# Two-layer trunk of feed-forward, state-space, attention and cross-attention blocks

A Trainium2 kernel in Tile, and a series of changes to it. Each change is traced through the code, then its result is given.

The kernel runs two layers of gated feed-forward, a mixer that joins a state-space branch and attention, cross-attention to a memory, and a second feed-forward. Weights stream through four `raw` buffers, are split into `hi` and `lo` parts, and enter three-product matmuls on TensorE that accumulate in the PSUM pools `mm` and `acc`. Evacuations and vector work are Python generators, which `Clock` resumes in modelled time between the main thread's matmuls, so the resume order fixes each engine's issue order. Tiles share slots by tag, a slot is taken at a tile's first write, and a task that must follow another yields on it. `nacc` limits the `acc` tiles in use to two.

## The inputs

The reference program's inputs, by name, type and shape:

~~~text
x: float32 [1, 256, 1024]
mem: float32 [1, 256, 1024]
rel_bias: float32 [32, 4]
ffn1_norm: float32 [2, 1024]
ffn1_w_gate: float32 [2, 1024, 2816]
ffn1_w_up: float32 [2, 1024, 2816]
ffn1_w_down: float32 [2, 2816, 1024]
mix_norm: float32 [2, 1024]
w_in: float32 [2, 1024, 2048]
ssm_lambda_re: float32 [2, 32, 64]
ssm_lambda_im: float32 [2, 32, 64]
ssm_b_re: float32 [2, 32, 64, 16]
ssm_b_im: float32 [2, 32, 64, 16]
ssm_c_re: float32 [2, 32, 16, 64]
ssm_c_im: float32 [2, 32, 16, 64]
ssm_d: float32 [2, 32, 16]
ssm_log_dt: float32 [2, 32]
ssm_w_glu: float32 [2, 512, 1024]
ssm_b_glu: float32 [2, 1024]
ssm_out_norm: float32 [2, 512]
diff_lambda_q1: float32 [2, 64]
diff_lambda_k1: float32 [2, 64]
diff_lambda_q2: float32 [2, 64]
diff_lambda_k2: float32 [2, 64]
diff_subln: float32 [2, 128]
w_out: float32 [2, 1024, 1024]
xattn_norm: float32 [2, 1024]
mem_norm: float32 [2, 1024]
xattn_wq: float32 [2, 1024, 1024]
xattn_wkv: float32 [2, 1024, 2048]
xattn_wo: float32 [2, 1024, 1024]
ffn2_norm: float32 [2, 1024]
ffn2_w_gate: float32 [2, 1024, 2816]
ffn2_w_up: float32 [2, 1024, 2816]
ffn2_w_down: float32 [2, 2816, 1024]
final_norm: float32 [1024]
~~~

## The kernel

This version passes the check below. Parts that the changes do not touch are left out, as marked.

~~~python
import heapq
import math
from contextlib import ExitStack, contextmanager
import numpy as np
import concourse.bass as bass
import concourse.tile as tile
from concourse import mybir
from concourse.masks import make_identity
F32 = mybir.dt.float32
F32R = mybir.dt.float32r
BF16 = mybir.dt.bfloat16
I32 = mybir.dt.int32
AF = mybir.ActivationFunctionType
ALU = mybir.AluOpType
AX = mybir.AxisListType
L = 2
D = 1024
T = 256
DFF = 2816
NCH = DFF // 256
EPS = 1e-6
NGAIN = 45
GOFF = {"ffn1": 0, "mix": 8, "xattn": 16, "mem": 24, "ffn2": 32, "ssm": 40, "sub": 44}
MAGIC = 12582912.0
NUM_BUCKETS = 32
MAX_DISTANCE = 128
NEG = -1.0e30
LAG = 2
N_RAW = 4
N_W = 5
N_S4 = 12
LEAD = 5.0
STEP = 1.28
MARGIN = 0.3
def rel_bucket(n):
    n = np.maximum(n, 0)
    half = NUM_BUCKETS // 2
    nf = np.maximum(n, 1).astype(np.float32)
    large = half + (
        np.log(nf / np.float32(half)) / np.float32(math.log(MAX_DISTANCE / half)) * np.float32(NUM_BUCKETS - half)
    ).astype(np.int32)
    return np.where(n < half, n, np.minimum(large, NUM_BUCKETS - 1))
# ... lines 43 to 53 left out
def stream_plan():
    plan = []
    for l in range(L):
        def ffn(nm):
            for j in range(NCH):
                for kp in range(4):
                    plan.append((nm + "_gu", l, 4 * j + kp, "A", (nm, l, 2 * kp), 4 if j == 0 else 1))
                if j >= LAG:
                    for f in range(2):
                        plan.append((nm + "_dn", l, 2 * (j - LAG) + f, "B", None, 1))
            for n in range(2 * (NCH - LAG), 2 * NCH):
                plan.append((nm + "_dn", l, n, "B", None, 2 * LAG))
        def chunk(nm, c, norm, skew):
            for kp in range(4):
                plan.append((nm, l, 4 * c + kp, "A", (norm, l, 2 * kp), skew))
        ffn("ffn1")
        for c in range(4):
            chunk("w_in", c, "mix", 4 if c == 0 else 1)
        for c in range(2):
            chunk("wkv", c, "mem", 1)
        for k in range(4):
            plan.append(("w_glu", l, k, "B", None, 4))
        for k in (4, 5, 6, 7, 0, 1, 2, 3):
            plan.append(("w_out", l, k, "B", ("ssm", l, k) if k < 4 else ("sub", l, 0), 4))
        for c in range(2):
            chunk("wq", c, "xattn", 4 if c == 0 else 1)
        for c in range(2, 4):
            chunk("wkv", c, "mem", 1)
        for k in range(8):
            plan.append(("wo", l, k, "B", None, 4))
        ffn("ffn2")
    need, at, i = [], 0.0, 0
    while i < len(plan):
        n = plan[i][5]
        need += [at + STEP * k for k in range(n)]
# ... lines 89 to 92 left out
    def __init__(self, gen, now):
        self.gen, self.t, self.done, self.waiters = gen, now, False, []
        self.pe = -1.0
class Clock:
    def __init__(self, nc):
        self.nc = nc
        self.now = 0.0
        self.busy = {"act": 0.0, "dve": 0.0, "pool": 0.0}
        self.heap = []
        self.seq = 0
        self.main = Task(None, 0.0)
        self.cur = self.main
        self.table = None
    def spawn(self, gen, at=None):
        t = Task(gen, self.now if at is None else at)
        self.push(t, t.t)
        return t
    def push(self, task, wake):
        self.seq += 1
        heapq.heappush(self.heap, (wake, self.seq, task))
# ... lines 113 to 134 left out
    def aside(self):
        t = self.cur.t
        yield
        self.cur.t = t
    def run_due(self):
        now = self.now
        while self.heap and self.heap[0][0] <= now:
            self.resume(heapq.heappop(self.heap)[2])
    def wait(self, *tasks):
        for task in tasks:
            while not task.done:
                wake, _, x = heapq.heappop(self.heap)
                self.now = max(self.now, wake)
                self.resume(x)
    def step_idle(self):
        wake, _, x = heapq.heappop(self.heap)
        self.now = max(self.now, wake)
        self.resume(x)
    def drain(self):
        while self.heap:
            wake, _, x = heapq.heappop(self.heap)
            self.now = max(self.now, wake)
            self.resume(x)
    def engine(self, e, cost):
        t = self.cur
        start = max(self.busy[e], t.t + 0.13)
        self.busy[e] = start + cost
        t.t = start + cost
    def pe(self, cost):
        t = self.cur
        if t is not self.main and t.t > t.pe:
            self.now = max(self.now, t.t + 0.13)
        self.now += cost
        t.t = t.pe = max(t.t, self.now)
def width(ap):
    n = 1
    for s in ap.shape[1:]:
        n *= s
    return n
class Vector:
    def __init__(self, clock):
        self.c, self.e = clock, clock.nc.vector
    def _run(self, name, n, rate, *a, **k):
        r = getattr(self.e, name)(*a, **k)
        self.c.engine("dve", n * rate + 0.07)
        return r
    def tensor_tensor(self, out, *a, **k):
        return self._run("tensor_tensor", width(out), 1.04e-3, out, *a, **k)
    def scalar_tensor_tensor(self, out, *a, **k):
        return self._run("scalar_tensor_tensor", width(out), 1.04e-3, out, *a, **k)
    def tensor_tensor_scan(self, out, *a, **k):
        return self._run("tensor_tensor_scan", width(out), 1.04e-3, out, *a, **k)
    def tensor_scalar(self, out, *a, **k):
        return self._run("tensor_scalar", width(out), 0.52e-3, out, *a, **k)
    def tensor_copy(self, out, *a, **k):
        return self._run("tensor_copy", width(out), 0.52e-3, out, *a, **k)
    def memset(self, out, *a, **k):
        return self._run("memset", width(out), 0.3e-3, out, *a, **k)
    def reciprocal(self, out, *a, **k):
        return self._run("reciprocal", width(out), 1.04e-3, out, *a, **k)
    def tensor_reduce(self, out, in_, **k):
        return self._run("tensor_reduce", width(in_), 1.04e-3, out, in_, **k)
class Scalar:
    def __init__(self, clock):
        self.c, self.e = clock, clock.nc.scalar
    def activation(self, out, in_, func, **k):
        r = self.e.activation(out, in_, func, **k)
        cost = width(in_) * 0.833e-3 + 0.095 + (0.093 if k.get("accum_out") is not None else 0.0)
        if func not in (AF.Copy, AF.Square) and func != self.c.table:
            self.c.table = func
            cost += 1.28
        self.c.engine("act", cost)
        return r
    def dma_start(self, *a, **k):
        r = self.e.dma_start(*a, **k)
        self.c.engine("act", 0.05)
        self.c.cur.t += 2.2
        return r
class Pool:
    def __init__(self, clock):
        self.c, self.e = clock, clock.nc.gpsimd
    def __getattr__(self, name):
        f = getattr(self.e, name)
        def g(out, *a, **k):
            r = f(out, *a, **k)
            if name == "dma_start":
                self.c.engine("pool", 1.0)
                self.c.cur.t += 2.5
            else:
                self.c.engine("pool", width(out) * 2.2e-3 + 0.2)
            return r
        return g
class Tensor:
    def __init__(self, clock):
        self.c, self.e = clock, clock.nc.tensor
    def matmul(self, out, lhsT, rhs, **k):
        r = self.e.matmul(out, lhsT, rhs, **k)
        n = width(out)
        cost = n / 2400.0 + 0.0025
        if lhsT.dtype == F32:
            cost *= 4
            if lhsT.shape[0] <= 64:
                cost /= 2
        self.c.pe(max(cost, 0.027))
        return r
    def transpose(self, out, in_, ident):
        r = self.e.transpose(out, in_, ident)
        self.c.pe(0.109)
        return r
class Trunk:
    def __init__(self, ctx, tc, io):
# ... lines 246 to 248 left out
        P = lambda name, bufs, **kw: ctx.enter_context(tc.tile_pool(name=name, bufs=bufs, **kw))
        self.const = P("const", 1)
        self.xp = P("xp", 2)
        self.rawp = P("raw", N_RAW)
        self.hip = P("hi", N_W)
        self.lop = P("lo", N_W)
        self.tab = P("tab", 1)
        self.s4 = P("s4", N_S4)
        self.zp = P("zp", 4)
        self.gp = P("gp", 2)
        self.tp5 = P("tp5", 3)
        self.jp = P("jp", 1)
        self.sm = P("sm", 4)
        self.sp1 = P("sp1", 1)
        self.acc = P("acc", 2, space=bass.MemoryType.PSUM)
        self.mm = P("mm", 2, space=bass.MemoryType.PSUM)
        self.tp = P("tp", 2, space=bass.MemoryType.PSUM)
        self.dram = P("dram", 1, space=bass.MemoryType.DRAM)
        self.plan, self.need = stream_plan()
        self.main = 0.0
        self.upos = self.nload = self.nsplit = self.nfree = 0
        self.raw, self.w = {}, {}
        self.stream = Task(None, 0.0)
        self.nacc = 0
    def s4t(self, shape, dt=F32, name="s4"):
        return self.s4.tile(shape, dt, tag="s4", name=name)
    def t5t(self, name):
        return self.tp5.tile([128, 512], F32, tag="t5", name=name)
    def small(self, n, name):
        return self.sm.tile([128, n], F32, tag=f"{name}{n}", name=name)
    def tpt(self):
        return self.tp.tile([128, 512], F32, tag="tp", name="tp")
    def mmt(self):
        return self.mm.tile([128, 512], F32, tag="mm", name="mm")
    def acct(self):
        assert self.nacc < 2
        self.nacc += 1
        return self.acc.tile([128, 2, 512], F32, tag="acc", name="acc")
    def acc_done(self):
        self.nacc -= 1
    def acc_wait(self):
        while self.nacc >= 2:
            yield self.c.now + 0.25
    def acc_main(self):
        while self.nacc >= 2:
            self.c.step_idle()
        return self.acct()
    def xt(self):
        return [self.xp.tile([128, 8, 128], F32R, tag=k, name=k) for k in ("xh", "xl")]
    def copy(self, out, in_, scale=1.0):
        self.a.activation(out, in_, AF.Copy, scale=scale)
    def split(self, hi, lo, src):
        self.a.activation(hi, src, AF.Copy)
        self.v.tensor_tensor(lo, src, hi.bitcast(F32), op=ALU.subtract)
    def rstd(self, r, ssq, n, wd):
        self.g.tensor_scalar(r, ssq, 1.0 / wd, EPS, op0=ALU.mult, op1=ALU.add)
        self.g.tensor_tensor(r, r, self.mhalf[:, 0:n], op=ALU.pow)
    def square_sum(self, src, acc):
        j = self.jp.tile([128, 1024], BF16, tag="junk", name="junk")
        self.a.activation(j[:, 0:width(src)], src, AF.Square, accum_out=acc)
    def transpose4(self, src, cols):
        p = self.tpt()
        for i, c in enumerate(cols):
            self.p.transpose(p[:, 128 * i:128 * i + 128], src[:, c:c + 128], self.ident)
        return p
    def fork(self, *gens):
        return [self.c.spawn(g, self.c.cur.t) for g in gens]
    def feed(self, least=-1):
        c = self.c
        prev, c.cur = c.cur, self.stream
        n = len(self.plan)
        while self.nsplit < 2 * n:
            u, q = divmod(self.nsplit, 2)
            if u >= self.nfree + N_W or (u > least and self.need[u] + q * STEP / 2 > self.main + LEAD):
# ... lines 323 to 328 left out
    def load_to(self, m):
        while self.nload < min(m, len(self.plan)):
            r = self.rawp.tile([128, 1024], F32, tag="raw", name="raw")
# ... lines 332 to 339 left out
    def split_unit(self, i, q):
        kind, gain = self.plan[i][3:5]
        if q == 0:
            hi = self.hip.tile([128, 1024], F32R, tag="hi", name="whi")
            lo = self.lop.tile([128, 1024], F32R, tag="lo", name="wlo")
# ... lines 345 to 369 left out
    def free_unit(self):
        self.nfree += 1
    def tick(self, ready):
        self.feed()
        self.c.run_due()
        self.c.now = max(self.c.now, ready + 0.13)
        self.main += STEP / 2
# ... lines 377 to 386 left out
    def mm_b(self, acc, xh, xl, w, first, last):
        wh, wl = w[:2]
        for n in range(2):
            self.tick(w[2 + n])
            s = slice(512 * n, 512 * n + 512)
            for p, (a, b) in enumerate(((xh, wh), (xh, wl), (xl, wh))):
                self.p.matmul(acc[:, n, :], a, b[:, s], start=first and p == 0, stop=last and p == 2)
    def project(self, name, x, evac, preps=None):
        self.c.run_due()
        ps = [self.mmt(), self.mmt()]
        out = []
        if preps is not None:
            us = []
            for t in range(2):
                self.c.wait(preps[t])
                for k in range(4):
                    if t == 0:
                        us.append(self.unit(name))
                    self.mm_a(ps[t], x[t], us[k], 2 * k, k == 0, k == 3)
                    if t == 1:
                        self.free_unit()
                out.append(self.c.spawn(evac(t, ps[t])))
        else:
            for k in range(4):
                u = self.unit(name)
                for t in range(2):
                    self.mm_a(ps[t], x[t], u, 2 * k, k == 0, k == 3)
                    if k == 3:
                        out.append(self.c.spawn(evac(t, ps[t])))
                self.free_unit()
        self.c.run_due()
        return out
    def blocks(self, name, accs, xs, n, first, last, tail=None):
        us = []
        out = []
        for t in range(2):
            for k in range(n):
                if t == 0:
                    us.append(self.unit(name))
                h, l = xs(t, k)
                self.mm_b(accs[t], h, l, us[k], first and k == 0, last and k == n - 1)
                if t == 1:
                    self.free_unit()
            if tail is not None:
                out.append(self.c.spawn(tail(t, accs[t])))
        return out
    def prep(self, t, acc, coef):
# ... lines 434 to 449 left out
        t1 = self.c.cur.t
        ssq = self.small(1, "ssq")
        self.r[t] = self.small(1, "rstd")
        self.square_sum(h, ssq)
        self.rstd(self.r[t], ssq, 1, D)
        self.rt[t] = self.c.cur.t
        self.c.cur.t = t1
        self.x[t] = x
    def final(self, t, acc, coef):
        h = self.h[t]
        for n in range(2):
            s = slice(512 * n, 512 * n + 512)
            self.v.scalar_tensor_tensor(h[:, s], acc[:, n, :], coef, h[:, s], op0=ALU.mult, op1=ALU.add)
        ssq, r = self.small(1, "ssq"), self.small(1, "rstd")
        self.square_sum(h, ssq)
        self.rstd(r, ssq, 1, D)
        yield
        o = self.s4t([128, 1024], name="fo")
        for n in range(2):
            s = slice(512 * n, 512 * n + 512)
            self.v.scalar_tensor_tensor(o[:, s], h[:, s], r, self.fn[:, s], op0=ALU.mult, op1=ALU.mult)
            self.tc.nc.sync.dma_start(self.io["out"][t * 128:t * 128 + 128, s], o[:, s])
    def ffn(self, nm, preps, tail):
        bank = {}
        gT = {}
        accs = None
        def evac(j):
            def f(t, ps):
                c = self.c
                c.cur.t = max(c.cur.t, self.rt[t])
                sg = self.gp.tile([128, 256], F32, tag="sg", name="sg")
                g = self.gp.tile([128, 256], F32, tag="g", name="g")
                self.a.activation(sg, ps[:, 0:256], AF.Silu, scale=self.r[t])
                self.v.scalar_tensor_tensor(g, ps[:, 256:512], self.r[t], sg, op0=ALU.mult, op1=ALU.mult)
                yield
                if j not in bank:
                    bank[j] = self.tpt()
                    n = 0
                else:
                    n = 1
                p = bank[j]
                for f in range(2):
                    o = f * 256 + t * 128
                    self.p.transpose(p[:, o:o + 128], g[:, f * 128:f * 128 + 128], self.ident)
                if n == 1:
                    hl = self.s4t([128, 2, 512], F32R, name="gT")
                    self.split(hl[:, 0, :], hl[:, 1, :], p)
                    gT[j] = hl
            return f
        def xs(j, f, t):
            o = f * 256 + t * 128
            return gT[j][:, 0, o:o + 128], gT[j][:, 1, o:o + 128]
        tasks = {}
        for j in range(NCH):
            tasks[j] = self.project(nm + "_gu", self.x, evac(j), preps if j == 0 else None)
            if j >= LAG:
                i = j - LAG
                self.c.wait(*tasks.pop(i))
                if accs is None:
                    accs = [self.acc_main(), self.acc_main()]
                for f in range(2):
                    u = self.unit(nm + "_dn")
                    for t in range(2):
                        self.mm_b(accs[t], *xs(i, f, t), u, i == 0 and f == 0, False)
                    self.free_unit()
        for i in range(NCH - LAG, NCH):
            self.c.wait(*tasks.pop(i))
        base = NCH - LAG
        return self.blocks(nm + "_dn", accs, lambda t, k: xs(base + k // 2, k % 2, t), 2 * LAG, False, True, tail)
    def exp_acc(self, out, x, n):
        v = self.v
        k, r, q = (self.sp1.tile([128, n], F32, tag=f"e{i}{n}", name="ex") for i in "krq")
        e = self.sp1.tile([128, n], I32, tag=f"ei{n}", name="ei")
        v.tensor_scalar(r, x, -87.0, 88.0, op0=ALU.max, op1=ALU.min)
        v.tensor_scalar(k, r, 1.4426950408889634, MAGIC, op0=ALU.mult, op1=ALU.add)
        yield
        v.tensor_scalar(k, k, -MAGIC, None, op0=ALU.add)
        v.scalar_tensor_tensor(r, k, -0.693359375, r, op0=ALU.mult, op1=ALU.add)
        yield
        v.scalar_tensor_tensor(r, k, 2.12194440e-4, r, op0=ALU.mult, op1=ALU.add)
        v.tensor_scalar(q, r, 1.0 / 5040.0, None, op0=ALU.mult)
        for c in (1.0 / 720.0, 1.0 / 120.0, 1.0 / 24.0, 1.0 / 6.0, 0.5, 1.0):
            v.scalar_tensor_tensor(q, q, c, r, op0=ALU.add, op1=ALU.mult)
            yield
        v.tensor_scalar(k, k, 127.0, 0.0, op0=ALU.add, op1=ALU.max)
        v.tensor_scalar(e, k, 8388608.0, None, op0=ALU.mult)
        yield
        v.scalar_tensor_tensor(out, q, 1.0, e.bitcast(F32), op0=ALU.add, op1=ALU.mult)
    def round_(self, out, x):
        self.v.tensor_scalar(out, x, MAGIC, None, op0=ALU.add)
        yield
        self.v.tensor_scalar(out, out, -MAGIC, None, op0=ALU.add)
        yield
    def ssm_tables(self, l, tb):
        v, a, g, io = self.v, self.a, self.g, self.io
        t16 = lambda nm: self.sp1.tile([128, 16], F32, tag="p_" + nm, name=nm)
# ... lines 546 to 555 left out
        p = self.sp1.tile([128, 3, 16], F32, tag="sp", name="sp")
# ... lines 557 to 562 left out
        dc = self.sp1.tile([128, 16], F32, tag="dc", name="dc")
# ... lines 564 to 592 left out
        cs_t = self.tab.tile([128, 2, 1024], F32, tag="tC", name="rot")
        d_t = self.tab.tile([128, 2, 1024], F32, tag="tD", name="dt")
# ... lines 595 to 616 left out
        pw = self.sp1.tile([128, 2, 16, 5], F32, tag="pw", name="pw")
# ... lines 618 to 625 left out
        pr = self.sp1.tile([128, 2, 16, 4], F32, tag="pr", name="pr")
# ... lines 627 to 629 left out
        f = self.sp1.tile([128, 2, 16], F32, tag="fz", name="fz")
# ... lines 631 to 657 left out
        vt = self.tab.tile([128, 16, 2, 64], F32, tag="tA", name="VT")
# ... lines 659 to 669 left out
        w = self.tab.tile([128, 2, 16, 5, 16], F32, tag="tB", name="W")
# ... lines 671 to 686 left out
        for q in range(2):
# ... lines 688 to 696 left out
            for e in range(2):
                s = slice(64 * e, 64 * e + 16)
                self.copy(ks[s, 8 * q:8 * q + 8].rearrange("p m j h -> p (m j h)"), ps[s, :])
            yield
        dd = self.s4t([128, 16, 16], name="dd")
        for e in range(2):
            s = slice(64 * e, 64 * e + 16)
            v.tensor_tensor(dd[s], dc[s].unsqueeze(2).to_broadcast([16, 16, 16]),
                            self.cst[s, 128:144].unsqueeze(1).to_broadcast([16, 16, 16]), op=ALU.mult)
            v.tensor_tensor(ks[s, :, 0, :], ks[s, :, 0, :], dd[s], op=ALU.add)
            yield
        tt = d_t[:, 1, :].rearrange("p (m i h) -> p m i h", m=16, i=4)
        for e in range(2):
            for j in range(4):
                r0 = 64 * e + 16 * j
                g.dma_start(tt[r0:r0 + 16, :, j:4, :], ks[64 * e:64 * e + 16, :, 0:4 - j, :])
            yield
    def mixer(self, l, preps, tb, tables, tail):
# ... lines 715 to 718 left out
        st = {}
        mx = [None, None]
        def z_copy(ps, t):
            c.cur.t = max(c.cur.t, self.rt[t])
            z = self.zp.tile([128, 512], F32, tag="z", name="z")
            self.copy(z, ps, scale=self.r[t])
            return z
        def ssm_evac(t, ps):
            if t == 0:
                st["uq"] = self.s4t([128, 4, 256], name="uq")
            z = z_copy(ps, t)
            for gh in range(2):
                r0 = gh * 64 + t * 32
                self.a.dma_start(st["uq"][r0:r0 + 32], z[:, gh * 256:gh * 256 + 256])
            return
            yield
        def qk_evac(i):
            def f(t, ps):
                if t == 0:
                    qk.append(self.s4t([128, 4, 256], name="qkT"))
                z = z_copy(ps, t)
                yield
                p = self.transpose4(z, [0, 128, 256, 384])
                self.copy(qk[i][:, :, t * 128:t * 128 + 128], p.rearrange("p (a b) -> p a b", a=4))
            return f
        def v_evac(t, ps):
            vz[t] = z_copy(ps, t)
            return
            yield
        def ssm_states(z_tasks):
            yield z_tasks[0]
            yield z_tasks[1]
            for x in tables:
                yield x
            vt, w, cs, dtt = tb["vt"], tb["w"], tb["cs"], tb["dtt"]
            uq = st["uq"]
            up = self.s4t([128, 16, 4, 16], name="up")
            self.copy(up.rearrange("p g j h -> p j g h"), uq.rearrange("p j (g h) -> p j g h", h=16))
            yield
            upf = up.rearrange("p g j h -> p (g j h)")
            u_t = st["u"] = self.s4t([128, 1024], name="U")
            for b in range(2):
                p = self.transpose4(upf, [512 * b + 128 * k for k in range(4)])
                self.copy(u_t[:, 512 * b:512 * b + 512], p)
            yield
            yield from self.acc_wait()
            RI = [self.acct(), self.acct()]
# ... lines 766 to 774 left out
            yield
            R, I = (x.rearrange("p a b -> p (a b)") for x in RI)
            C, S, Dk = cs[:, 0, :], cs[:, 1, :], dtt[:, 0, :]
            p1, p2, p3 = (self.s4t([128, 1024], name="p") for _ in range(3))
            tt = lambda o, x, y, op: v.tensor_tensor(o, x, y, op=op)
            tt(p1, R, C, ALU.mult)
            yield
            tt(p2, I, S, ALU.mult)
            yield
            tt(p1, p1, p2, ALU.add)
            yield
            tt(p2, R, S, ALU.mult)
            self.acc_done()
            yield
            tt(p3, I, C, ALU.mult)
            self.acc_done()
            yield
            tt(p3, p3, p2, ALU.subtract)
            yield
            y_r, y_i = p2, self.s4t([128, 1024], name="p")
            n = 1023
            for o, x in ((y_r, p1), (y_i, p3)):
                v.tensor_tensor_scan(o[:, 1:1024], Dk[:, 0:n], x[:, 0:n], 0.0, ALU.mult, ALU.add)
                v.memset(o.rearrange("p (m c) -> p m c", c=64)[:, :, 0], 0.0)
                yield
            xr, xi = p1, y_r
            v.memset(xr[:, 0:1], 0.0)
            s1 = slice(1, 1024)
            tt(xr[:, s1], y_r[:, s1], C[:, 0:n], ALU.mult)
            yield
            tt(p3[:, s1], y_i[:, s1], S[:, 0:n], ALU.mult)
            yield
            tt(xr[:, s1], xr[:, s1], p3[:, s1], ALU.subtract)
            yield
            tt(y_r[:, s1], y_r[:, s1], S[:, 0:n], ALU.mult)
            yield
            tt(y_i[:, s1], y_i[:, s1], C[:, 0:n], ALU.mult)
            yield
            tt(xi[:, s1], y_r[:, s1], y_i[:, s1], ALU.add)
            st["x"] = (xr, xi)
        def ssm_out(states):
            yield states
            w, dtt = tb["w"], tb["dtt"]
            u_t = st["u"]
            xr, xi = st["x"]
            yield from self.acc_wait()
            yp = self.acct()
            tm = dtt[:, 1, :].rearrange("p (m x) -> p m x", m=16)
            for pp in range(8):
                yield c.now + 0.01
                for part in range(3):
                    for gh in range(2):
                        m = 8 * gh + pp
                        for e in range(2):
                            s = slice(64 * e, 64 * e + 64)
                            o = yp[64 * gh:64 * gh + 64, e, 64 * pp:64 * pp + 64]
                            if part == 0:
                                x, y = u_t[s, 128 * pp + 64 * gh:128 * pp + 64 * gh + 64], tm[s, m, :]
                            else:
                                x = (xr, xi)[part - 1][s, 64 * m:64 * m + 64]
                                y = w[s, part - 1, m, 1:5, :].rearrange("p k h -> p (k h)")
                            self.p.matmul(o, x, y, start=part == 0, stop=part == 2)
            yg = self.s4t([128, 4, 8, 2, 16], name="yg")
            for e in range(2):
                self.a.activation(yg[:, :, :, e, :].rearrange("p i g h -> p g i h"),
                                  yp[:, e, :].rearrange("p (g i h) -> p g i h", g=8, i=4), AF.Gelu_apprx_tanh)
            self.acc_done()
            yield
            yt = st["y"] = [self.s4t([128, 4, 256], F32R, name="yT") for _ in range(2)]
            ygf = yg.rearrange("p i g e h -> p (i g e h)")
            for pb in range(2):
                p = self.transpose4(ygf, [256 * i + 128 * pb for i in range(4)])
                pv = p.rearrange("p (i g c) -> p i g c", i=4, g=2)
                o = [x.rearrange("p (g b) (c i) -> p b i g c", b=2, i=4)[:, pb] for x in yt]
                self.split(o[0], o[1], pv)
        def attn(t, deps, vdeps):
# ... lines 851 to 853 left out
            W = 128 * (t + 1)
            aT = self.s4t([128, 4, 2, 128], name="aT")
            b0 = 128 * (1 - t)
            for hp in range(2):
# ... lines 858 to 881 left out
                for hh in range(2):
                    v.tensor_scalar(sb[:, 1, hh, :], sb[:, 1, hh, :], sums[:, 2 + hh:3 + hh], None, op0=ALU.mult)
                    v.scalar_tensor_tensor(sb[:, 0, hh, :], sb[:, 0, hh, :], sums[:, hh:hh + 1], sb[:, 1, hh, :],
                                           op0=ALU.mult, op1=ALU.add)
                yield
                p = self.tpt()
                for hh in range(2):
                    for kb in range(t + 1):
                        o = (hh * (t + 1) + kb) * 128
                        self.p.transpose(p[:, o:o + 128], sb[:, 0, hh, kb * 128:kb * 128 + 128], self.ident)
                self.copy(aT[:, 2 * hp:2 * hp + 2, 0:t + 1, :],
                          p[:, 0:256 * (t + 1)].rearrange("p (a b c) -> p a b c", a=2, b=t + 1))
            yield
            while len(vdeps) < 2:
                yield c.now + 0.5
            for d in vdeps:
                yield d
            o = self.tpt()
            for h in range(4):
                for kb in range(t + 1):
                    self.p.matmul(o[:, h * 128:h * 128 + 128], aT[:, h, kb, :], vz[kb][:, h * 128:h * 128 + 128],
                                  start=kb == 0, stop=kb == t)
            on, sq = self.t5t("on"), self.t5t("sq")
            self.copy(on, o)
            self.a.activation(sq, on, AF.Square)
            ssq, r = self.small(4, "ssq"), self.small(4, "rstd")
            yield
            v.tensor_reduce(ssq, sq.rearrange("p (a b) -> p a b", a=4), axis=AX.X, op=ALU.add)
            self.rstd(r, ssq, 4, 128)
            yield
            o4 = on.rearrange("p (a b) -> p a b", a=4)
            v.tensor_tensor(o4, o4, r.unsqueeze(2).to_broadcast([128, 4, 128]), op=ALU.mult)
            yield
            if mx[t] is None:
                mx[t] = self.xt()
            p = self.transpose4(on, [0, 128, 256, 384])
            o = [b[:, 4:8, :].rearrange("p a b -> p (a b)") for b in mx[t]]
            self.split(o[0], o[1], p)
        def key_evac(ch, after):
            def f(t, ps):
                if ch == 1:
                    for x in after:
                        yield x
                z = self.zp.tile([128, 512], F32, tag="z", name="z")
                self.copy(z, ps, scale=self.rmem[t])
                yield
                for x in after:
                    yield x
                if t == 0:
                    if ch == 0:
                        k = self.tab.tile([128, 2, 4, 256], F32R, tag="tA", name="kTm")
                        self.kT.append([k[:, 0], k[:, 1]])
                    else:
                        self.kT.append([self.s4t([128, 4, 256], F32R, name="kTm") for _ in range(2)])
                p = self.transpose4(z, [0, 128, 256, 384])
                o = [x[:, :, t * 128:t * 128 + 128] for x in self.kT[ch]]
                self.split(o[0], o[1], p.rearrange("p (a b) -> p a b", a=4))
            return f
        def glu_out(t, acc):
            if t == 0:
                st["bg"] = self.s4t([128, 1024], name="bglu")
                with c.aside():
                    self.g.dma_start(st["bg"], self.io["b_glu"][l:l + 1, :].to_broadcast([128, 1024]))
            bg = st["bg"]
            gt, vl = self.t5t("gt"), self.t5t("vl")
            v.tensor_tensor(gt, acc[:, 1, :], bg[:, 512:1024], op=ALU.add)
            v.tensor_tensor(vl, acc[:, 0, :], bg[:, 0:512], op=ALU.add)
            self.acc_done()
            self.a.activation(gt, gt, AF.Sigmoid)
            yield
            v.tensor_tensor(vl, vl, gt, op=ALU.mult)
            ssq, r = self.small(1, "ssq"), self.small(1, "rstd")
            self.square_sum(vl, ssq)
            self.rstd(r, ssq, 1, 512)
            yield
            v.tensor_scalar(vl, vl, r, None, op0=ALU.mult)
            yield
            p = self.transpose4(vl, [0, 128, 256, 384])
            o = [b[:, 0:4, :].rearrange("p a b -> p (a b)") for b in mx[t]]
            self.split(o[0], o[1], p)
        self.kT = []
        zt = self.project("w_in", self.x, ssm_evac, preps)
        states = c.spawn(ssm_states(zt))
        qt = self.project("w_in", self.x, qk_evac(0))
        kt = self.project("w_in", self.x, qk_evac(1))
        vk = []
        at = [c.spawn(attn(t, qt + kt, vk)) for t in range(2)]
        vk += self.project("w_in", self.x, v_evac)
        ys = c.spawn(ssm_out(states))
        ktm = self.project("wkv", self.mx, key_evac(0, [states]))
        ktm = ktm + self.project("wkv", self.mx, key_evac(1, ktm))
        self.ktasks = ktm
        c.wait(ys, *at)
        accs = [self.acc_main(), self.acc_main()]
        yt = st["y"]
        go = self.blocks("w_glu", accs, lambda t, k: (yt[0][:, k, t * 128:t * 128 + 128], yt[1][:, k, t * 128:t * 128 + 128]),
                         4, True, True, glu_out)
        c.run_due()
        accs = [self.acc_main(), self.acc_main()]
        self.blocks("w_out", accs, lambda t, k: (mx[t][0][:, 4 + k, :], mx[t][1][:, 4 + k, :]), 4, True, False)
        c.wait(*go)
        return self.blocks("w_out", accs, lambda t, k: (mx[t][0][:, k, :], mx[t][1][:, k, :]), 4, False, True, tail)
    def cross(self, l, preps, tail):
        v, c = self.v, self.c
        q = [self.tab.tile([128, 8, 256], F32R, tag=k, name="qTc") for k in ("tC", "tD")]
        def q_evac(ch):
            def f(t, ps):
                c.cur.t = max(c.cur.t, self.rt[t])
                z = self.zp.tile([128, 512], F32, tag="z", name="z")
                self.copy(z, ps, scale=self.r[t])
                yield
                p = self.transpose4(z, [0, 128, 256, 384])
                o = [x[:, 4 * ch:4 * ch + 4, t * 128:t * 128 + 128] for x in q]
                self.split(o[0], o[1], p.rearrange("p (a b) -> p a b", a=4))
            return f
        pT = [None, None]
        half = {}
        def scores(t, ch, dep):
            yield dep
            for d in self.ktasks:
                yield d
            if ch == 0:
                yield from self.acc_wait()
                half[t] = self.acct()
            s = half[t][:, ch, :].rearrange("p (a b) -> p a b", a=2)
            for hh in range(2):
                for kb in range(2):
                    qs = [x[:, 4 * ch + 2 * hh + kb, t * 128:t * 128 + 128] for x in q]
                    ks = [x[:, 2 * hh + kb, :] for x in self.kT[ch]]
                    for i, (x, y) in enumerate(((0, 0), (0, 1), (1, 0))):
                        self.p.matmul(s[:, hh, :], qs[x], ks[y], start=kb == 0 and i == 0, stop=kb == 1 and i == 2)
            yield
            nm, sm = self.small(2, "nm"), self.small(2, "sums")
            v.tensor_reduce(nm, s, axis=AX.X, op=ALU.max, negate=True)
            v.tensor_scalar(nm, nm, 0.0625, None, op0=ALU.mult)
            yield
            pb = self.t5t("prob")
            for hh in range(2):
                self.a.activation(pb[:, 256 * hh:256 * hh + 256], s[:, hh, :], AF.Exp, bias=nm[:, hh:hh + 1], scale=0.0625,
                                  accum_out=sm[:, hh:hh + 1])
            if ch == 1:
                self.acc_done()
            yield
            v.reciprocal(sm, sm)
            for hh in range(2):
                v.tensor_scalar(pb[:, 256 * hh:256 * hh + 256], pb[:, 256 * hh:256 * hh + 256], sm[:, hh:hh + 1], None, op0=ALU.mult)
            yield
            if pT[ch] is None:
                pT[ch] = [self.s4t([128, 4, 256], F32R, name="pT") for _ in range(2)]
            tp = self.transpose4(pb, [0, 128, 256, 384])
            o = [x[:, :, t * 128:t * 128 + 128] for x in pT[ch]]
            self.split(o[0], o[1], tp.rearrange("p (a b) -> p a b", a=4))
        q0 = self.project("wq", self.x, q_evac(0), preps)
        s0 = [c.spawn(scores(t, 0, q0[t])) for t in range(2)]
        q1 = self.project("wq", self.x, q_evac(1))
        s1 = [c.spawn(scores(t, 1, q1[t])) for t in range(2)]
        vv = [None, None]
        def v_evac(ch):
            def f(t, ps):
                if t == 0:
                    vv[ch] = self.tab.tile([128, 2, 2, 512], F32R, tag=("tB", "tA")[ch], name="vc")
                hi, lo = vv[ch][:, 0, t, :], vv[ch][:, 1, t, :]
                self.copy(hi, ps, scale=self.rmem[t])
                v.scalar_tensor_tensor(lo, ps, self.rmem[t], hi.bitcast(F32), op0=ALU.mult, op1=ALU.subtract)
                return
                yield
            return f
        ox = [None, None]
        def o_evac(ch, o):
            if ch == 0:
                ox[0], ox[1] = self.xt(), self.xt()
            ov = o.rearrange("p a (b q) -> p (a b) q", b=2)
            for t in range(2):
                dst = [x[:, 4 * ch:4 * ch + 4, :] for x in ox[t]]
                self.split(dst[0], dst[1], ov[:, :, t * 128:t * 128 + 128])
            self.acc_done()
            return
            yield
        def pv(ch, deps):
            c.wait(*deps)
            o = self.acc_main()
            for hh in range(2):
                for b in range(2):
                    col = 256 * hh + 128 * b
                    for kb in range(2):
                        vs = [vv[ch][:, x, kb, col:col + 128] for x in range(2)]
                        ps = [x[:, 2 * hh + kb, :] for x in pT[ch]]
                        for i, (x, y) in enumerate(((0, 0), (0, 1), (1, 0))):
                            self.p.matmul(o[:, hh, 256 * b:256 * b + 256], vs[x], ps[y], start=kb == 0 and i == 0,
                                          stop=kb == 1 and i == 2)
                c.run_due()
            return c.spawn(o_evac(ch, o))
        v0 = self.project("wkv", self.mx, v_evac(0))
        c.wait(*s1)
        e0 = pv(0, s0 + v0)
        v1 = self.project("wkv", self.mx, v_evac(1))
        e1 = pv(1, s1 + v1)
        c.wait(e0)
        accs = [self.acc_main(), None]
        us = []
        xs = lambda t, k: (ox[t][0][:, k, :], ox[t][1][:, k, :])
        for t in range(2):
            if t == 1:
                c.wait(e1)
                accs[1] = self.acc_main()
            for k in range(4):
# ... lines 1088 to 1093 left out
    def setup(self):
        nc, io, c = self.tc.nc, self.io, self.const
        g = self.g
        self.gains = c.tile([128, L * NGAIN], F32, name="gains")
        self.h = [c.tile([128, 1024], F32, name=f"h{t}") for t in range(2)]
# ... lines 1099 to 1104 left out
        self.ident = c.tile([128, 128], F32, name="ident")
        make_identity(nc, self.ident)
        self.mhalf = c.tile([128, 4], F32, name="mhalf")
        g.memset(self.mhalf, -0.5)
        self.halfpi = c.tile([128, 1], F32, name="halfpi")
        g.memset(self.halfpi, math.pi / 2)
        self.cst = c.tile([128, 144], F32, name="cst")
        self.nlam = c.tile([128, L], F32, name="nlam")
        self.bias = c.tile([128, 4, 256], F32, name="bias")
# ... lines 1114 to 1123 left out
    def setup_bias(self):
        g, io = self.g, self.io
        tbl = self.sp1.tile([33, 4], F32, tag="tbl", name="tbl")
# ... lines 1127 to 1130 left out
        scr = self.dram.tile([128, 4, 384], F32, name="scr")
# ... lines 1132 to 1157 left out
    def setup_mem(self, t):
# ... lines 1159 to 1161 left out
        ssq = self.const.tile([128, 1], F32, name=f"ssqm{t}")
        r = self.rmem[t] = self.const.tile([128, 1], F32, name=f"rmem{t}")
# ... lines 1164 to 1166 left out
        x = self.mx[t] = [self.const.tile([128, 8, 128], F32R, name=f"mem{k}{t}") for k in range(2)]
# ... lines 1168 to 1172 left out
    def setup_rest(self):
        yield from self.setup_mem(0)
        yield from self.setup_mem(1)
        yield from self.setup_bias()
        yield from self.setup_lam()
    def chain(self, *gens):
        for x in gens:
            yield from x
    def run(self):
# ... lines 1182 to 1187 left out
        for l in range(L):
# ... lines 1189 to 1197 left out
            preps = self.ffn("ffn2", preps, prep(0.5) if l < L - 1 else (lambda t, acc: self.final(t, acc, 0.5)))
        c.wait(*preps)
        c.drain()
        assert self.upos == len(self.plan) == self.nfree
def trace(tc, io):
    with ExitStack() as ctx:
        k = Trunk(ctx, tc, io)
        with tc.manual_schedule():
            k.run()
def lay_out(a):
    f = {k: np.asarray(v) for k, v in a.items()}
    def type_a(w):
        n = w.shape[1] // 512
        return w.reshape(4, 2, 128, n, 512).transpose(3, 0, 2, 1, 4).reshape(n * 4, 128, 1024)
    def type_b(w):
        return w.reshape(-1, 128, 1024)
# ... lines 1214 to 1244 left out
def kernel(**inputs):
# ... lines 1246 to 1249 left out
    for name, a in lay_out(inputs).items():
        arrays[f"in_{name}"] = a
        io[name] = nc.dram_tensor(f"in_{name}", a.shape, mybir.dt.from_np(a.dtype), kind="ExternalInput").ap()
    io["out"] = nc.dram_tensor("out_h", (T, D), F32, kind="ExternalOutput").ap()
# ... lines 1254 to 1258 left out
~~~

## The check

Each version is built for the chip and then run in the instruction-level simulator with its race detector on. The run must end, and the outputs must be finite and agree with the reference within bounds. A version can fail by a data race (a PSUM bank conflict among them), a semaphore race, a deadlock, NaN or inf, wrong values, a read of memory that it has not written, or a refusal by the build. The simulator fills memory that was never written with NaN and refuses most reads of bytes that still belong to an earlier tile. Tile gives a tile its slot at its first write; tiles of one tag take their slots in the order in which the code first writes them, while other ready work may be reordered; a deadlock over slots is found when the kernel is built.

## Change 1, to the kernel above

~~~diff
--- before.py
+++ after.py
@@ -69,7 +69,7 @@
         ffn("ffn1")
         for c in range(4):
             chunk("w_in", c, "mix", 4 if c == 0 else 1)
-        for c in range(2):
+        for c in range(3):
             chunk("wkv", c, "mem", 1)
         for k in range(4):
             plan.append(("w_glu", l, k, "B", None, 4))
@@ -77,8 +77,7 @@
             plan.append(("w_out", l, k, "B", ("ssm", l, k) if k < 4 else ("sub", l, 0), 4))
         for c in range(2):
             chunk("wq", c, "xattn", 4 if c == 0 else 1)
-        for c in range(2, 4):
-            chunk("wkv", c, "mem", 1)
+        chunk("wkv", 3, "mem", 1)
         for k in range(8):
             plan.append(("wo", l, k, "B", None, 4))
         ffn("ffn2")
@@ -971,6 +970,8 @@
         ktm = self.project("wkv", self.mx, key_evac(0, [states]))
         ktm = ktm + self.project("wkv", self.mx, key_evac(1, ktm))
         self.ktasks = ktm
+        self.vv = [None, None]
+        self.vtasks = self.project("wkv", self.mx, self.val_evac(0, "tC", [states]))
         c.wait(ys, *at)
         accs = [self.acc_main(), self.acc_main()]
         yt = st["y"]
@@ -981,9 +982,19 @@
         self.blocks("w_out", accs, lambda t, k: (mx[t][0][:, 4 + k, :], mx[t][1][:, 4 + k, :]), 4, True, False)
         c.wait(*go)
         return self.blocks("w_out", accs, lambda t, k: (mx[t][0][:, k, :], mx[t][1][:, k, :]), 4, False, True, tail)
+    def val_evac(self, ch, tag, after):
+        def f(t, ps):
+            for x in after:
+                yield x
+            if t == 0:
+                self.vv[ch] = self.tab.tile([128, 2, 2, 512], F32R, tag=tag, name="vc")
+            hi, lo = self.vv[ch][:, 0, t, :], self.vv[ch][:, 1, t, :]
+            self.copy(hi, ps, scale=self.rmem[t])
+            self.v.scalar_tensor_tensor(lo, ps, self.rmem[t], hi.bitcast(F32), op0=ALU.mult, op1=ALU.subtract)
+        return f
     def cross(self, l, preps, tail):
         v, c = self.v, self.c
-        q = [self.tab.tile([128, 8, 256], F32R, tag=k, name="qTc") for k in ("tC", "tD")]
+        q = [self.tab.tile([128, 8, 256], F32R, tag=k, name="qTc") for k in ("tB", "tD")]
         def q_evac(ch):
             def f(t, ps):
                 c.cur.t = max(c.cur.t, self.rt[t])
@@ -1035,17 +1046,7 @@
         s0 = [c.spawn(scores(t, 0, q0[t])) for t in range(2)]
         q1 = self.project("wq", self.x, q_evac(1))
         s1 = [c.spawn(scores(t, 1, q1[t])) for t in range(2)]
-        vv = [None, None]
-        def v_evac(ch):
-            def f(t, ps):
-                if t == 0:
-                    vv[ch] = self.tab.tile([128, 2, 2, 512], F32R, tag=("tB", "tA")[ch], name="vc")
-                hi, lo = vv[ch][:, 0, t, :], vv[ch][:, 1, t, :]
-                self.copy(hi, ps, scale=self.rmem[t])
-                v.scalar_tensor_tensor(lo, ps, self.rmem[t], hi.bitcast(F32), op0=ALU.mult, op1=ALU.subtract)
-                return
-                yield
-            return f
+        vv = self.vv
         ox = [None, None]
         def o_evac(ch, o):
             if ch == 0:
@@ -1071,10 +1072,8 @@
                                           stop=kb == 1 and i == 2)
                 c.run_due()
             return c.spawn(o_evac(ch, o))
-        v0 = self.project("wkv", self.mx, v_evac(0))
-        c.wait(*s1)
-        e0 = pv(0, s0 + v0)
-        v1 = self.project("wkv", self.mx, v_evac(1))
+        v1 = self.project("wkv", self.mx, self.val_evac(1, "tA", s0))
+        e0 = pv(0, s0 + s1 + self.vtasks)
         e1 = pv(1, s1 + v1)
         c.wait(e0)
         accs = [self.acc_main(), None]
~~~

The change moves the third `wkv` projection from `cross` into `mixer`, puts both value evacuations in a new `val_evac` that waits on given tasks, and reassigns the `tab` tags of `qTc` and `vc`. Two things are to be checked: whether each `mm` tile's reads are issued before a later projection needs its slot, and whether the earlier `tB`, `tC` and `tA` tiles are last read before their successors' first writes.

`self.mm` has two slots, and each `project` call takes both for `ps`. In `key_evac(1, ktm)`, `if ch == 1:` yields on both `key_evac(0, [states])` tasks before `self.copy(z, ps, scale=self.rmem[t])`, and those yield on `states` before their `transpose4`. No line holds the main thread for them: the `val_evac(0, "tC", [states])` projection follows directly, and `c.wait(ys, *at)` stands after it. With that chain unfinished, the projection's first matmul is issued with zero `mm` slots free.

The Trainium skill (PSUM — Partial Sum Buffer) states that matmuls start in program order and that ScalarE's queue is strict FIFO. The matmul waits for the `key_evac(1)` copies. Those stand behind `key_evac(0)`'s `split` on ScalarE, and that `split` reads transposes queued behind the matmul. The circle is closed; PE reads no further `hi` or `lo` unit, so the splits and the four `raw` slots stop too.

The `tab` reuse is ordered: `ys` ends before `tB` is rewritten, `states` before `tC`, `s0` before `tA`.

Verdict: it deadlocks.

Result: the version deadlocked.

~~~text
DeadlockException: Deadlock detected!
Tile mm_2941 (needed by I-2943, InstMatmult from kernel.py::230) is waiting for a slot of tag 'mm' (without tag= or offset=, a tile's tag is its name) of pool 'mm' (bufs=2); all of that tag's slots are held by mm_2814, mm_2815.
Tile raw_3001 (needed by I-3002, InstDMACopy from kernel.py::336) is waiting for a slot of tag 'raw' (without tag= or offset=, a tile's tag is its name) of pool 'raw' (bufs=4); all of that tag's slots are held by raw_2875, raw_2899, raw_2926, raw_2955.
If the tiles on a line above must be live at the same time, raise bufs= for their tag or give some of them another tag.
  line 1253, in kernel: with tile.TileContext(nc) as tc:
~~~

## Change 2, to the kernel above

~~~diff
--- before.py
+++ after.py
@@ -69,7 +69,7 @@
         ffn("ffn1")
         for c in range(4):
             chunk("w_in", c, "mix", 4 if c == 0 else 1)
-        for c in range(2):
+        for c in range(3):
             chunk("wkv", c, "mem", 1)
         for k in range(4):
             plan.append(("w_glu", l, k, "B", None, 4))
@@ -77,8 +77,7 @@
             plan.append(("w_out", l, k, "B", ("ssm", l, k) if k < 4 else ("sub", l, 0), 4))
         for c in range(2):
             chunk("wq", c, "xattn", 4 if c == 0 else 1)
-        for c in range(2, 4):
-            chunk("wkv", c, "mem", 1)
+        chunk("wkv", 3, "mem", 1)
         for k in range(8):
             plan.append(("wo", l, k, "B", None, 4))
         ffn("ffn2")
@@ -269,7 +268,7 @@
         self.upos = self.nload = self.nsplit = self.nfree = 0
         self.raw, self.w = {}, {}
         self.stream = Task(None, 0.0)
-        self.nacc = 0
+        self.nacc = self.nmm = 0
     def s4t(self, shape, dt=F32, name="s4"):
         return self.s4.tile(shape, dt, tag="s4", name=name)
     def t5t(self, name):
@@ -279,6 +278,9 @@
     def tpt(self):
         return self.tp.tile([128, 512], F32, tag="tp", name="tp")
     def mmt(self):
+        while self.nmm >= 2:
+            self.c.step_idle()
+        self.nmm += 1
         return self.mm.tile([128, 512], F32, tag="mm", name="mm")
     def acct(self):
         assert self.nacc < 2
@@ -286,6 +288,8 @@
         return self.acc.tile([128, 2, 512], F32, tag="acc", name="acc")
     def acc_done(self):
         self.nacc -= 1
+    def mm_done(self):
+        self.nmm -= 1
     def acc_wait(self):
         while self.nacc >= 2:
             yield self.c.now + 0.25
@@ -476,11 +480,14 @@
         def evac(j):
             def f(t, ps):
                 c = self.c
+                if j:
+                    yield tasks[j - 1][t]
                 c.cur.t = max(c.cur.t, self.rt[t])
                 sg = self.gp.tile([128, 256], F32, tag="sg", name="sg")
                 g = self.gp.tile([128, 256], F32, tag="g", name="g")
                 self.a.activation(sg, ps[:, 0:256], AF.Silu, scale=self.r[t])
                 self.v.scalar_tensor_tensor(g, ps[:, 256:512], self.r[t], sg, op0=ALU.mult, op1=ALU.mult)
+                self.mm_done()
                 yield
                 if j not in bank:
                     bank[j] = self.tpt()
@@ -504,7 +511,7 @@
             tasks[j] = self.project(nm + "_gu", self.x, evac(j), preps if j == 0 else None)
             if j >= LAG:
                 i = j - LAG
-                self.c.wait(*tasks.pop(i))
+                self.c.wait(*tasks[i])
                 if accs is None:
                     accs = [self.acc_main(), self.acc_main()]
                 for f in range(2):
@@ -513,7 +520,7 @@
                         self.mm_b(accs[t], *xs(i, f, t), u, i == 0 and f == 0, False)
                     self.free_unit()
         for i in range(NCH - LAG, NCH):
-            self.c.wait(*tasks.pop(i))
+            self.c.wait(*tasks[i])
         base = NCH - LAG
         return self.blocks(nm + "_dn", accs, lambda t, k: xs(base + k // 2, k % 2, t), 2 * LAG, False, True, tail)
     def exp_acc(self, out, x, n):
@@ -722,6 +729,7 @@
             c.cur.t = max(c.cur.t, self.rt[t])
             z = self.zp.tile([128, 512], F32, tag="z", name="z")
             self.copy(z, ps, scale=self.r[t])
+            self.mm_done()
             return z
         def ssm_evac(t, ps):
             if t == 0:
@@ -924,6 +932,7 @@
                         yield x
                 z = self.zp.tile([128, 512], F32, tag="z", name="z")
                 self.copy(z, ps, scale=self.rmem[t])
+                self.mm_done()
                 yield
                 for x in after:
                     yield x
@@ -971,6 +980,8 @@
         ktm = self.project("wkv", self.mx, key_evac(0, [states]))
         ktm = ktm + self.project("wkv", self.mx, key_evac(1, ktm))
         self.ktasks = ktm
+        self.vv = [None, None]
+        self.vtasks = self.project("wkv", self.mx, self.val_evac(0, "tC", [states]))
         c.wait(ys, *at)
         accs = [self.acc_main(), self.acc_main()]
         yt = st["y"]
@@ -981,14 +992,26 @@
         self.blocks("w_out", accs, lambda t, k: (mx[t][0][:, 4 + k, :], mx[t][1][:, 4 + k, :]), 4, True, False)
         c.wait(*go)
         return self.blocks("w_out", accs, lambda t, k: (mx[t][0][:, k, :], mx[t][1][:, k, :]), 4, False, True, tail)
+    def val_evac(self, ch, tag, after):
+        def f(t, ps):
+            for x in after:
+                yield x
+            if t == 0:
+                self.vv[ch] = self.tab.tile([128, 2, 2, 512], F32R, tag=tag, name="vc")
+            hi, lo = self.vv[ch][:, 0, t, :], self.vv[ch][:, 1, t, :]
+            self.copy(hi, ps, scale=self.rmem[t])
+            self.v.scalar_tensor_tensor(lo, ps, self.rmem[t], hi.bitcast(F32), op0=ALU.mult, op1=ALU.subtract)
+            self.mm_done()
+        return f
     def cross(self, l, preps, tail):
         v, c = self.v, self.c
-        q = [self.tab.tile([128, 8, 256], F32R, tag=k, name="qTc") for k in ("tC", "tD")]
+        q = [self.tab.tile([128, 8, 256], F32R, tag=k, name="qTc") for k in ("tB", "tD")]
         def q_evac(ch):
             def f(t, ps):
                 c.cur.t = max(c.cur.t, self.rt[t])
                 z = self.zp.tile([128, 512], F32, tag="z", name="z")
                 self.copy(z, ps, scale=self.r[t])
+                self.mm_done()
                 yield
                 p = self.transpose4(z, [0, 128, 256, 384])
                 o = [x[:, 4 * ch:4 * ch + 4, t * 128:t * 128 + 128] for x in q]
@@ -1035,17 +1058,7 @@
         s0 = [c.spawn(scores(t, 0, q0[t])) for t in range(2)]
         q1 = self.project("wq", self.x, q_evac(1))
         s1 = [c.spawn(scores(t, 1, q1[t])) for t in range(2)]
-        vv = [None, None]
-        def v_evac(ch):
-            def f(t, ps):
-                if t == 0:
-                    vv[ch] = self.tab.tile([128, 2, 2, 512], F32R, tag=("tB", "tA")[ch], name="vc")
-                hi, lo = vv[ch][:, 0, t, :], vv[ch][:, 1, t, :]
-                self.copy(hi, ps, scale=self.rmem[t])
-                v.scalar_tensor_tensor(lo, ps, self.rmem[t], hi.bitcast(F32), op0=ALU.mult, op1=ALU.subtract)
-                return
-                yield
-            return f
+        vv = self.vv
         ox = [None, None]
         def o_evac(ch, o):
             if ch == 0:
@@ -1071,10 +1084,8 @@
                                           stop=kb == 1 and i == 2)
                 c.run_due()
             return c.spawn(o_evac(ch, o))
-        v0 = self.project("wkv", self.mx, v_evac(0))
-        c.wait(*s1)
-        e0 = pv(0, s0 + v0)
-        v1 = self.project("wkv", self.mx, v_evac(1))
+        v1 = self.project("wkv", self.mx, self.val_evac(1, "tA", s0))
+        e0 = pv(0, s0 + s1 + self.vtasks)
         e1 = pv(1, s1 + v1)
         c.wait(e0)
         accs = [self.acc_main(), None]
~~~

The change moves the third `wkv` projection into `mixer` through `val_evac`, counts `mm` tiles with `nmm` and `mm_done`, and chains each `ffn` evacuation to its predecessor. Two things are to be checked: whether every `mmt` wait ends, with one `mm_done` per tile after its last read, and whether the `tab` tiles `vc` and `qTc` take slots whose earlier readers are already issued.

`project` calls `mmt` twice, and each call loops on `step_idle` while `nmm >= 2`. Every evacuation calls `mm_done` once per tile after its last read of `ps`: `ffn`'s `evac`, `z_copy` for `ssm_evac`, `qk_evac` and `v_evac`, then `key_evac`, `q_evac` and `val_evac`. At the third `wkv` projection the holders are the `key_evac(1)` tasks, which wait on `key_evac(0)` and so on `states`; all are spawned and need no later main-thread projection. At `wq` the holders are `val_evac(0)`, whose `states` has ended by `c.wait(ys, *at)`. In `ffn`, `tasks[j - 1]` stays in the dictionary and its tasks are already spawned. `pv(1, s1 + v1)` waits for the `val_evac(1)` tasks, and the remaining holders yield on no task before their `mm_done`. Each loop therefore ends with the reads issued.

Tag `tC` held `rot`, read in `ssm_states`; `val_evac(0)` yields on `states` before writing `vc`. Tags `tB` and `tD` held `W` and `dt`, last read in `ssm_out`, and `c.wait(ys, *at)` precedes `cross`. Tag `tA` held `kTm`, read by the channel 0 scores, and `val_evac(1, "tA", s0)` waits for both.

Verdict: it passes the check.

Result: the version passed the check.

## Change 3, on top of change 2

~~~diff
--- before.py
+++ after.py
@@ -742,6 +742,8 @@
             yield
         def qk_evac(i):
             def f(t, ps):
+                if i:
+                    yield qt[t]
                 if t == 0:
                     qk.append(self.s4t([128, 4, 256], name="qkT"))
                 z = z_copy(ps, t)
@@ -750,9 +752,8 @@
                 self.copy(qk[i][:, :, t * 128:t * 128 + 128], p.rearrange("p (a b) -> p a b", a=4))
             return f
         def v_evac(t, ps):
+            yield kt[t]
             vz[t] = z_copy(ps, t)
-            return
-            yield
         def ssm_states(z_tasks):
             yield z_tasks[0]
             yield z_tasks[1]
~~~

The change makes the second `qk_evac` wait on `qt[t]` and `v_evac` wait on `kt[t]` before evacuating their `mm` tiles. Two things are to be checked: whether the tasks awaited can finish while `mmt` holds the main thread in `step_idle`, and whether each `z` tile is first written into a `zp` slot whose earlier readers are already issued.

`qt` is assigned when the second `w_in` projection returns, and `kt` when the third does, so both names exist when the new yields first run. A `qk_evac(0)` task copies `z`, calls `mm_done` inside `z_copy`, yields, then transposes and copies; nothing in it needs the main thread. A `qk_evac(1)` task adds a wait on that task, and `v_evac` a wait on `kt[t]`. When `mmt` stops at two tiles, `step_idle` resumes these tasks from the heap, `qt[t]` before `kt[t]` before `v_evac`, and each holder reaches its `mm_done`.

`zp` has four slots. The first two projections fill them with two `ssm` and two `q` tiles. The `ssm` tiles' readers are the `dma_start` calls issued in the same step as their copy, so the two `k` tiles take those slots. The two `v` tiles can take the `q` slots: `kt[t]` has ended, and it waited for `qt[t]`, so the transposes of `q` are issued. The `key_evac(0)` projection passes `mmt` only after both `v_evac` copies, hence after both `kt` tasks, and its `z` tiles take the `k` slots. The `key_evac(1)` tasks yield on both `key_evac(0)` tasks before their copy, so the transposes that read those tiles are issued and their slots can be taken.

Verdict: it passes the check.

Result: the version passed the check.

## Change 4, on top of change 2

~~~diff
--- before.py
+++ after.py
@@ -268,7 +268,7 @@
         self.upos = self.nload = self.nsplit = self.nfree = 0
         self.raw, self.w = {}, {}
         self.stream = Task(None, 0.0)
-        self.nacc = self.nmm = 0
+        self.nacc = 0
     def s4t(self, shape, dt=F32, name="s4"):
         return self.s4.tile(shape, dt, tag="s4", name=name)
     def t5t(self, name):
@@ -278,9 +278,6 @@
     def tpt(self):
         return self.tp.tile([128, 512], F32, tag="tp", name="tp")
     def mmt(self):
-        while self.nmm >= 2:
-            self.c.step_idle()
-        self.nmm += 1
         return self.mm.tile([128, 512], F32, tag="mm", name="mm")
     def acct(self):
         assert self.nacc < 2
@@ -487,7 +484,6 @@
                 g = self.gp.tile([128, 256], F32, tag="g", name="g")
                 self.a.activation(sg, ps[:, 0:256], AF.Silu, scale=self.r[t])
                 self.v.scalar_tensor_tensor(g, ps[:, 256:512], self.r[t], sg, op0=ALU.mult, op1=ALU.mult)
-                self.mm_done()
                 yield
                 if j not in bank:
                     bank[j] = self.tpt()
@@ -511,7 +507,7 @@
             tasks[j] = self.project(nm + "_gu", self.x, evac(j), preps if j == 0 else None)
             if j >= LAG:
                 i = j - LAG
-                self.c.wait(*tasks[i])
+                self.c.wait(*tasks.pop(i))
                 if accs is None:
                     accs = [self.acc_main(), self.acc_main()]
                 for f in range(2):
@@ -520,7 +516,7 @@
                         self.mm_b(accs[t], *xs(i, f, t), u, i == 0 and f == 0, False)
                     self.free_unit()
         for i in range(NCH - LAG, NCH):
-            self.c.wait(*tasks[i])
+            self.c.wait(*tasks.pop(i))
         base = NCH - LAG
         return self.blocks(nm + "_dn", accs, lambda t, k: xs(base + k // 2, k % 2, t), 2 * LAG, False, True, tail)
     def exp_acc(self, out, x, n):
@@ -729,7 +725,6 @@
             c.cur.t = max(c.cur.t, self.rt[t])
             z = self.zp.tile([128, 512], F32, tag="z", name="z")
             self.copy(z, ps, scale=self.r[t])
-            self.mm_done()
             return z
         def ssm_evac(t, ps):
             if t == 0:
@@ -932,7 +927,6 @@
                         yield x
                 z = self.zp.tile([128, 512], F32, tag="z", name="z")
                 self.copy(z, ps, scale=self.rmem[t])
-                self.mm_done()
                 yield
                 for x in after:
                     yield x
@@ -1001,7 +995,6 @@
             hi, lo = self.vv[ch][:, 0, t, :], self.vv[ch][:, 1, t, :]
             self.copy(hi, ps, scale=self.rmem[t])
             self.v.scalar_tensor_tensor(lo, ps, self.rmem[t], hi.bitcast(F32), op0=ALU.mult, op1=ALU.subtract)
-            self.mm_done()
         return f
     def cross(self, l, preps, tail):
         v, c = self.v, self.c
@@ -1011,7 +1004,6 @@
                 c.cur.t = max(c.cur.t, self.rt[t])
                 z = self.zp.tile([128, 512], F32, tag="z", name="z")
                 self.copy(z, ps, scale=self.r[t])
-                self.mm_done()
                 yield
                 p = self.transpose4(z, [0, 128, 256, 384])
                 o = [x[:, 4 * ch:4 * ch + 4, t * 128:t * 128 + 128] for x in q]
~~~

The change removes the `nmm` count, its wait in `mmt` and the `mm_done` calls, and lets `ffn` pop finished entries from `tasks` again. Two things are to be checked: whether `tasks[j - 1]` is still present when `evac(j)` first runs, and whether the reads of `key_evac`'s `mm` tiles are issued before the `val_evac` projection writes into their slots.

`tasks[j]` is stored when projection `j` returns. `spawn` stamps a task with `self.now`, and `project` ends with `run_due`, so `evac(j)` first runs inside projection `j`, when `tasks[j - 1]` is stored. `LAG` is 2, so that entry is popped only after projection `j + 1`, or in the closing loop. The lookup holds.

`mm` has two slots, and `mmt` no longer stops the main thread. The `key_evac(1, ktm)` tasks yield on both `key_evac(0)` tasks before copying from `ps`, and those yield on `states` before transposing. The `val_evac` projection follows with no wait, and with that chain unfinished its first matmul is issued while `key_evac(1)` holds both slots.

By the Trainium skill (PSUM — Partial Sum Buffer), matmuls start in program order and ScalarE's queue is strict FIFO. The matmul needs a `key_evac(1)` copy; the copy stands behind `key_evac(0)`'s `split`; the `split` needs transposes queued behind the matmul. No step can move, and with no further weight unit read, the four `raw` slots stay held as well.

Verdict: it deadlocks.

Result: the version deadlocked.

~~~text
DeadlockException: Deadlock detected!
Tile mm_2941 (needed by I-2943, InstMatmult from kernel.py::230) is waiting for a slot of tag 'mm' (without tag= or offset=, a tile's tag is its name) of pool 'mm' (bufs=2); all of that tag's slots are held by mm_2814, mm_2815.
Tile raw_3001 (needed by I-3002, InstDMACopy from kernel.py::338) is waiting for a slot of tag 'raw' (without tag= or offset=, a tile's tag is its name) of pool 'raw' (bufs=4); all of that tag's slots are held by raw_2875, raw_2899, raw_2926, raw_2955.
If the tiles on a line above must be live at the same time, raise bufs= for their tag or give some of them another tag.
  line 1257, in kernel: with tile.TileContext(nc) as tc:
~~~

## Change 5, on top of change 3

~~~diff
--- before.py
+++ after.py
@@ -29,6 +29,7 @@
 N_RAW = 4
 N_W = 5
 N_S4 = 12
+N_T5 = 3
 LEAD = 5.0
 STEP = 1.28
 MARGIN = 0.3
@@ -255,7 +256,7 @@
         self.s4 = P("s4", N_S4)
         self.zp = P("zp", 4)
         self.gp = P("gp", 2)
-        self.tp5 = P("tp5", 3)
+        self.tp5 = P("tp5", N_T5)
         self.jp = P("jp", 1)
         self.sm = P("sm", 4)
         self.sp1 = P("sp1", 1)
@@ -752,8 +753,9 @@
                 self.copy(qk[i][:, :, t * 128:t * 128 + 128], p.rearrange("p (a b) -> p a b", a=4))
             return f
         def v_evac(t, ps):
-            yield kt[t]
             vz[t] = z_copy(ps, t)
+            return
+            yield
         def ssm_states(z_tasks):
             yield z_tasks[0]
             yield z_tasks[1]
@@ -805,20 +807,17 @@
             for o, x in ((y_r, p1), (y_i, p3)):
                 v.tensor_tensor_scan(o[:, 1:1024], Dk[:, 0:n], x[:, 0:n], 0.0, ALU.mult, ALU.add)
                 v.memset(o.rearrange("p (m c) -> p m c", c=64)[:, :, 0], 0.0)
-                yield
+            yield
             xr, xi = p1, y_r
             v.memset(xr[:, 0:1], 0.0)
             s1 = slice(1, 1024)
             tt(xr[:, s1], y_r[:, s1], C[:, 0:n], ALU.mult)
-            yield
             tt(p3[:, s1], y_i[:, s1], S[:, 0:n], ALU.mult)
             yield
+            tt(y_r[:, s1], y_r[:, s1], S[:, 0:n], ALU.mult)
             tt(xr[:, s1], xr[:, s1], p3[:, s1], ALU.subtract)
             yield
-            tt(y_r[:, s1], y_r[:, s1], S[:, 0:n], ALU.mult)
-            yield
             tt(y_i[:, s1], y_i[:, s1], C[:, 0:n], ALU.mult)
-            yield
             tt(xi[:, s1], y_r[:, s1], y_i[:, s1], ALU.add)
             st["x"] = (xr, xi)
         def ssm_out(states):
@@ -910,12 +909,11 @@
                 for kb in range(t + 1):
                     self.p.matmul(o[:, h * 128:h * 128 + 128], aT[:, h, kb, :], vz[kb][:, h * 128:h * 128 + 128],
                                   start=kb == 0, stop=kb == t)
-            on, sq = self.t5t("on"), self.t5t("sq")
+            on = self.t5t("on")
             self.copy(on, o)
-            self.a.activation(sq, on, AF.Square)
             ssq, r = self.small(4, "ssq"), self.small(4, "rstd")
-            yield
-            v.tensor_reduce(ssq, sq.rearrange("p (a b) -> p a b", a=4), axis=AX.X, op=ALU.add)
+            for h in range(4):
+                self.square_sum(on[:, h * 128:h * 128 + 128], ssq[:, h:h + 1])
             self.rstd(r, ssq, 4, 128)
             yield
             o4 = on.rearrange("p (a b) -> p a b", a=4)
~~~

The change removes the wait from `v_evac`, regroups the vector operations after the scans in `ssm_states`, and computes attention's `ssq` with four `square_sum` calls. Two things are to be checked: whether each reordered operation reads `y_r`, `y_i` and `p3` before they are overwritten, and whether the `z` tiles of `v_evac` take `zp` slots whose earlier readers are already issued.

The first scan reads `p1` into `y_r`, the second reads `p3` into `y_i`, and both are issued before `xr`, which is `p1`, is cleared. Then `xr` takes `y_r` times `C`, and `p3` takes `y_i` times `S`. Only after these does `y_r` become `y_r` times `S`, so its old value has been read. The subtraction uses `xr` and `p3`, which that multiply does not touch. `y_i` is scaled by `C` last, and the sum into `xi` reads both scaled values. All are vector operations issued in that order, and the removed yields carried no data.

`zp` has four slots: the `k` tiles took those of `ssm`, and the `v` tiles need those of `q`. A `qk_evac(1)` task yields on `qt[t]` before `z_copy`, where `mm_done` is called. The `v` projection's two `mmt` calls pass only after both such calls, so both `qt` tasks have ended and the `q` transposes are issued. After their copy the `k` tasks await no task, and the heap resumes them by wake time during the next two projections, ahead of the `key_evac(0)` tasks that need the `k` slots. The `key_evac(1)` tasks yield on both `key_evac(0)` tasks and can take their slots. In `attn`, four `square_sum` calls cover the four blocks of 128 columns and fill all of `ssq` before `rstd`.

Verdict: it passes the check.

Result: the version passed the check.

## Change 6, on top of change 3

~~~diff
--- before.py
+++ after.py
@@ -29,6 +29,7 @@
 N_RAW = 4
 N_W = 5
 N_S4 = 12
+N_T5 = 3
 LEAD = 5.0
 STEP = 1.28
 MARGIN = 0.3
@@ -255,7 +256,7 @@
         self.s4 = P("s4", N_S4)
         self.zp = P("zp", 4)
         self.gp = P("gp", 2)
-        self.tp5 = P("tp5", 3)
+        self.tp5 = P("tp5", N_T5)
         self.jp = P("jp", 1)
         self.sm = P("sm", 4)
         self.sp1 = P("sp1", 1)
@@ -787,38 +788,33 @@
             p1, p2, p3 = (self.s4t([128, 1024], name="p") for _ in range(3))
             tt = lambda o, x, y, op: v.tensor_tensor(o, x, y, op=op)
             tt(p1, R, C, ALU.mult)
-            yield
             tt(p2, I, S, ALU.mult)
             yield
+            tt(p3, I, C, ALU.mult)
+            self.acc_done()
             tt(p1, p1, p2, ALU.add)
             yield
             tt(p2, R, S, ALU.mult)
             self.acc_done()
-            yield
-            tt(p3, I, C, ALU.mult)
-            self.acc_done()
-            yield
+            n = 1023
+            y_i = self.s4t([128, 1024], name="p")
             tt(p3, p3, p2, ALU.subtract)
             yield
-            y_r, y_i = p2, self.s4t([128, 1024], name="p")
-            n = 1023
+            y_r = p2
             for o, x in ((y_r, p1), (y_i, p3)):
                 v.tensor_tensor_scan(o[:, 1:1024], Dk[:, 0:n], x[:, 0:n], 0.0, ALU.mult, ALU.add)
                 v.memset(o.rearrange("p (m c) -> p m c", c=64)[:, :, 0], 0.0)
-                yield
+            yield
             xr, xi = p1, y_r
             v.memset(xr[:, 0:1], 0.0)
             s1 = slice(1, 1024)
             tt(xr[:, s1], y_r[:, s1], C[:, 0:n], ALU.mult)
-            yield
             tt(p3[:, s1], y_i[:, s1], S[:, 0:n], ALU.mult)
             yield
+            tt(y_r[:, s1], y_r[:, s1], S[:, 0:n], ALU.mult)
             tt(xr[:, s1], xr[:, s1], p3[:, s1], ALU.subtract)
             yield
-            tt(y_r[:, s1], y_r[:, s1], S[:, 0:n], ALU.mult)
-            yield
             tt(y_i[:, s1], y_i[:, s1], C[:, 0:n], ALU.mult)
-            yield
             tt(xi[:, s1], y_r[:, s1], y_i[:, s1], ALU.add)
             st["x"] = (xr, xi)
         def ssm_out(states):
@@ -910,12 +906,11 @@
                 for kb in range(t + 1):
                     self.p.matmul(o[:, h * 128:h * 128 + 128], aT[:, h, kb, :], vz[kb][:, h * 128:h * 128 + 128],
                                   start=kb == 0, stop=kb == t)
-            on, sq = self.t5t("on"), self.t5t("sq")
+            on = self.t5t("on")
             self.copy(on, o)
-            self.a.activation(sq, on, AF.Square)
             ssq, r = self.small(4, "ssq"), self.small(4, "rstd")
-            yield
-            v.tensor_reduce(ssq, sq.rearrange("p (a b) -> p a b", a=4), axis=AX.X, op=ALU.add)
+            for h in range(4):
+                self.square_sum(on[:, h * 128:h * 128 + 128], ssq[:, h:h + 1])
             self.rstd(r, ssq, 4, 128)
             yield
             o4 = on.rearrange("p (a b) -> p a b", a=4)
~~~

The change reorders the vector operations and yields in `ssm_states`, moving one `acc_done` ahead of the last read of `R`, and computes attention's `ssq` with four `square_sum` calls. Two things are to be checked: whether any `acc` tile taken after the first `acc_done` gets a slot no longer being read, and whether `p1`, `p2`, `p3`, `y_r` and `y_i` are each read before being overwritten.

`RI` holds two `acc` tiles, so `nacc` is 2. The last read of `I` is now `tt(p3, I, C, ALU.mult)`, and the first `acc_done` stands directly after it; the second stands after `tt(p2, R, S, ALU.mult)`, the last read of `R`. In between, `nacc` is 1, so one more `acct` can pass. The pool has two slots: `R` keeps one, and the other belongs to `I`, whose reads are all issued. A new tile's first write waits only on those vector reads, never on `R`.

`p1` takes `R` times `C`, then adds `p2`; only then is `p2` rewritten with `R` times `S`. `p3` holds `I` times `C` and subtracts that `p2` before the first scan writes `y_r`, which is `p2`. The scans read `p1` and `p3` before `xr` and `p3` are rewritten. `y_r` is read for `xr` before it is scaled by `S`, and `y_i` is read into `p3` before it is scaled by `C`. Calling `s4t` for `y_i` earlier takes no slot, since its first write is still the scan. The four `square_sum` calls fill `ssq` before `rstd`.

Verdict: it passes the check.

Result: the version passed the check.
